# A change to a kernel

A Trainium2 kernel in raw Bass. Each change is traced through the code before it is run; then its result is given, and at the end why.

## The inputs

From the reference program:

~~~python
D_MODEL = 2048
BATCH = 1
SEQ = 256
DEPTH = 1
N_META = 16
D_ATTN = D_MODEL // 2
N_HEADS_SB = 16
HEAD_DIM_SB = D_ATTN // N_HEADS_SB
D_POOL = D_MODEL // 4
POOL_WINDOWS = (2, 4, 8, 16)
N_POOL_GROUPS = len(POOL_WINDOWS)
POOL_GROUP_DIM = D_POOL // N_POOL_GROUPS
D_CONV = D_MODEL // 4
CONV_WIDTH = 31
D_MIX = D_ATTN + D_POOL + D_CONV
D_IN_PROJ = 3 * D_ATTN + D_POOL + 2 * D_CONV
D_FF = ((8 * D_MODEL + 3 * 256 - 1) // (3 * 256)) * 256
BLOCK_Q = 128
EPS = 1e-6
kernel_name = "hybrid_stickbreak_pool_conformer_trunk"
_drawn_inputs = setup_inputs
def setup_inputs(seed: int = 0) -> dict:
    key = jax.random.key(seed)
    ks = jax.random.split(key, 20)
    f32 = jnp.float32
    def nrm(k, shape, scale):
        return jax.random.normal(k, shape, f32) * scale
    def gain(k, shape):
        return 1.0 + 0.05 * jax.random.normal(k, shape, f32)
    return {
        "x": nrm(ks[0], (BATCH, SEQ, D_MODEL), 1.0),
        "meta_tokens": nrm(ks[1], (N_META, D_MODEL), 1.0),
        "pre_mix_g": gain(ks[2], (DEPTH, D_MODEL)),
        "w_in": nrm(ks[3], (DEPTH, D_MODEL, D_IN_PROJ), D_MODEL ** -0.5),
        "w_pool": nrm(ks[4], (DEPTH, N_POOL_GROUPS, POOL_GROUP_DIM, POOL_GROUP_DIM), POOL_GROUP_DIM ** -0.5),
        "pool_scale": gain(ks[5], (DEPTH, D_POOL)),
        "w_dw": nrm(ks[6], (DEPTH, CONV_WIDTH, D_CONV), CONV_WIDTH ** -0.5),
        "b_dw": nrm(ks[7], (DEPTH, D_CONV), 0.02),
        "conv_ln_g": gain(ks[8], (DEPTH, D_CONV)),
        "conv_ln_b": nrm(ks[9], (DEPTH, D_CONV), 0.02),
        "w_pw": nrm(ks[10], (DEPTH, D_CONV, D_CONV), D_CONV ** -0.5),
        "mix_out_g": gain(ks[11], (DEPTH, D_MIX)),
        "w_out": nrm(ks[12], (DEPTH, D_MIX, D_MODEL), D_MIX ** -0.5),
        "post_mix_g": gain(ks[13], (DEPTH, D_MODEL)),
        "pre_ffn_g": gain(ks[14], (DEPTH, D_MODEL)),
        "w_gate": nrm(ks[15], (DEPTH, D_MODEL, D_FF), D_MODEL ** -0.5),
        "w_up": nrm(ks[16], (DEPTH, D_MODEL, D_FF), D_MODEL ** -0.5),
        "w_down": nrm(ks[17], (DEPTH, D_FF, D_MODEL), D_FF ** -0.5),
        "post_ffn_g": gain(ks[18], (DEPTH, D_MODEL)),
    }
def setup_inputs(seed=0):
    import zlib
    import numpy as np
    out = dict(_drawn_inputs(seed))
    spreads = {}
    factors = {'pool_scale': 2.684, 'b_dw': 3.513, 'conv_ln_b': 7.02}
    for name, (base, spread) in spreads.items():
        noise = np.random.default_rng([zlib.crc32(name.encode()), seed]).standard_normal(out[name].shape)
        drawn = base * np.exp(spread * noise) if base else spread * noise
        out[name] = __import__('jax').numpy.asarray(drawn.astype(out[name].dtype))
    for name, factor in factors.items():
        out[name] = (out[name] * factor).astype(out[name].dtype)
    return out
~~~

## The kernel

This version passes the check below. Parts that the changes do not touch are left out, as marked.

~~~python
from contextlib import ExitStack
import concourse.bass as bass
from concourse import mybir
F32 = mybir.dt.float32
F32R = mybir.dt.float32r
ALU = mybir.AluOpType
ACT = mybir.ActivationFunctionType
AX = mybir.AxisListType
P = 128
EPS = 1e-6
NEG = -1e30
WSLOTS = 4
CK = 4
BLK = 256
DCOLS = 512
LAG = 3
WARM_LOAD, WARM_ROWS, WARM_PARTS, WARM_FFN = 26, 10, 4, 30
POOL_TILES = 2
def build_trunk(nc, x, meta, pre_mix_g, w_in, w_pool, pool_scale, w_dw, b_dw, conv_ln_g, conv_ln_b, w_pw,
                mix_out_g, w_out, post_mix_g, pre_ffn_g, w_gate, w_up, w_down, post_ffn_g, out):
    _, SEQ, D = x.shape
    META = meta.shape[0]
    TOK = META + SEQ
    NQ = SEQ // P
    KT = D // P
    TAPS, DC = w_dw.shape[1], w_dw.shape[2]
    NPG, PG = w_pool.shape[1], w_pool.shape[2]
    DP = NPG * PG
    DA = D - DP - DC
    DH = 64
    FF = w_gate.shape[2]
    FT = FF // P
    CT = DC // P
    PT = DP // P
    KPAD = 3 * P
    GROUPS = DA // BLK
    HPG = BLK // DH
    assert NQ == 2 and P < TOK - P and TOK <= KPAD and PG == P
    Q_CONV = 0
    Q_POOL = Q_CONV + 4 * CK
    Q_ATT = Q_POOL + 2 * CK
    PER_G = 3 * CK
    Q_OUT = Q_ATT + GROUPS * PER_G
    FIRST = 5
    NOB = D // BLK
    Q_FFN = Q_OUT + NOB * CK
    NFB = FF // BLK
    Q_DOWN = Q_FFN + 2 * CK * NFB
    DN = D // DCOLS
    DCH = FT // 2
    SC = (Q_ATT + PER_G)
    C_POOL, C_A, C_GATE = 3 * DA, 3 * DA + DP, 3 * DA + DP + DC
    def attn_at(n):
        g, h = n // HPG, n % HPG
        if g == GROUPS - 1:
            return Q_OUT + 1 + h + h // 2
        return SC + PER_G * g + 1 + 2 * h
    NH = GROUPS * HPG
    HEAD_AT = {attn_at(n): n for n in range(NH)}
    VT_AT = {SC + PER_G * g - 1: g for g in range(GROUPS)}
    Q_TAPS = Q_POOL + CK
    VT = CT - POOL_TILES
    VEC_AT, TURN_AT = 3, 4
    PE_MIX = Q_POOL + 12
    PE_SSP = Q_POOL + 16
    PE_LNM = Q_TAPS + TAPS - 1
    PE_LNV = PE_LNM + 4
    PE_PW = PE_LNV + 9
    PE_SSC = PE_PW + 6
    PE_SSA = Q_OUT + 12
# ... lines 71 to 73 left out
    OC = CK // 2
# ... lines 75 to 77 left out
    T_AT = {Q_OUT + OC * n + OC - 1 + 4: j for n, (part, j) in enumerate(out_parts) if part == "attn"}
    Y_AT = {(at if j < NOB - 1 else Q_FFN - 1 + 4): j for at, j in T_AT.items()}
    OUT_PIECES = [(0, slice(0, D // 8)), (0, slice(D // 8, D // 2)), (0, slice(D // 2, D)),
                  (1, slice(0, D // 2)), (1, slice(D // 2, D))]
    with ExitStack() as ctx:
        top = [(nc.sbuf_base + 63) // 64 * 64]
        def place(nbytes):
            at = top[0]
            top[0] += nbytes
            return at
        def sb_at(name, shape, dt, at):
            return nc.alloc_sbuf_tensor_at(name, shape, dt, offset=at)
        CE = CK * BLK
# ... lines 91 to 105 left out
        a_c = place(4 * 1152)
        cst = sb_at("cst", [P, 1152], F32, a_c)
        a_ff = place(4 * FT * 2 * SEQ)
        ffn = sb_at("ffn", [P, FT, 2, SEQ], F32R, a_ff)
        AR = (FT - KT) * 2 * SEQ
        arena = sb_at("arena", [P, AR], F32, a_ff + 4 * KT * 2 * SEQ)
        assert top[0] <= nc.sbuf_usable_end
        def carve(tensor, at, *dims):
            n = 1
            for d in dims:
                n *= d
            ap = tensor[:, at:at + n]
            if len(dims) == 2:
                ap = ap.rearrange("p (a b) -> p a b", a=dims[0])
            if len(dims) == 3:
                ap = ap.rearrange("p (a b c) -> p a b c", a=dims[0], b=dims[1])
            return ap, at + n
        ident, c = carve(cst, 0, P)
        ones, c = carve(cst, c, P)
        NV = 4 * KT + PT + 3 * CT
        NB = NV - KT
        vec, c = carve(cst, c, NV)
        dw, c = carve(cst, c, TAPS * CT)
# ... lines 129 to 136 left out
        V_PRE, V_MIX, V_POST, V_FFN = 0, KT, 2 * KT, 3 * KT
        V_PS, V_BDW = 4 * KT, 4 * KT + PT
        V_LNG, V_LNB = V_BDW + CT, V_BDW + 2 * CT
# ... lines 140 to 145 left out
        GP = TAPS - 1
        SM = TOK - META + (TOK - P) + (TOK - 2 * P)
        S0, S1, S2 = 0, TOK - META, TOK - META + TOK - P
        glu, c = carve(arena, 0, CT, GP + TOK)
        xsm = arena[:, c:c + D]
        cy, c = carve(arena, c, CT, SEQ)
        mf, c = carve(arena, c, CT, SEQ)
        mask, c = carve(arena, c, SM)
        negtri, c = carve(arena, c, P)
        negones, c = carve(arena, c, P)
        rside, c = carve(arena, c, SEQ)
        ra, c = carve(arena, c, SEQ)
        qb, kb, vb, vT = [None] * 2, [None] * 2, [None] * 2, [None] * 2
        grow, e = carve(arena, c, P)
        vrow, e = carve(arena, e, P)
        drow, e = carve(arena, e, P)
        a_s, e = carve(arena, e, 2, TOK)
# ... lines 163 to 167 left out
        vT[0], c = carve(arena, c, 3, BLK)
        over = c
        qb[1], c = carve(arena, c, 2, SEQ)
        kb[1], c = carve(arena, c, 2, KPAD)
        vb[1], c = carve(arena, c, 2, KPAD)
        vT[1], c = carve(arena, c, 3, BLK)
        zm, c = carve(arena, c, 2, SM)
        lg, c = carve(arena, c, SM)
        sp, c = carve(arena, c, 2, SM)
        wt, c = carve(arena, c, 4, SM)
        assert c <= AR
        ptmp, c = carve(arena, c, POOL_TILES, SEQ)
        xr, e = carve(arena, over, 3, D)
        assert e <= c
        pu, e = carve(arena, over, PT, TOK)
        pw0, e = carve(arena, e, PT, TOK)
        pw1, e = carve(arena, e, PT, TOK)
        pooled, e = carve(arena, e, PT, SEQ)
# ... lines 186 to 194 left out
        ps = ctx.enter_context(nc.psum_tensor("ps", [P, 8, 512], F32))
        def sem(name):
            return ctx.enter_context(nc.semaphore(name))
        slot_free = sem("slot_free")
        raw_landed = [sem(f"raw_landed{s}") for s in range(WSLOTS)]
        hi_done, lo_done, chunks_used = sem("hi_done"), sem("lo_done"), sem("chunks_used")
        x_landed = [sem(f"x_landed{m}") for m in range(3)]
        grow_landed, vec_landed, sw_landed, gbc_landed, stored = (
            sem("grow_landed"), sem("vec_landed"), sem("sw_landed"), sem("gbc_landed"), sem("stored"))
        const_step, const_ready, pads_ready, pads0, lg_done = (
            sem("const_step"), sem("const_ready"), sem("pads_ready"), sem("pads0"), sem("lg_done"))
        ss_dve, ss_act, r0_done, xs_dve, xs_act = (
            sem("ss_dve"), sem("ss_act"), sem("r0_done"), sem("xs_dve"), sem("xs_act"))
        grow_turned, grow_done, vec_turned, vec_done, u_made, xt_made, xt_kept, u_hi, u_lo = (
            sem("grow_turned"), sem("grow_done"), sem("vec_turned"), sem("vec_done"), sem("u_made"), sem("xt_made"),
            sem("xt_kept"), sem("u_hi"), sem("u_lo"))
        a_kept, gate_sig, glu_done, tap_done = sem("a_kept"), sem("gate_sig"), sem("glu_done"), sem("tap_done")
        pu_kept, pool_step, mix_made, pm_done, ssp_made, rp_done, pn_done, pool_hi, pool_lo = (
# ... lines 213 to 219 left out
            sem("v_kept"), sem("q_kept"), sem("k_kept"), sem("vt_made"), sem("vt_kept"))
        z_made, zm_done, log_step, sp_done, sum_made, lw_done, wt_done, o_made, o_sq, o_hi, o_acc, o_lo = (
            sem(n) for n in ("z_made", "zm_done", "log_step", "sp_done", "sum_made", "lw_done", "wt_done", "o_made",
                             "o_sq", "o_hi", "o_acc", "o_lo"))
        ssa_made, ra_done, t_done, y_done, y_sq, y_gain, y_acc = (
            sem(n) for n in ("ssa_made", "ra_done", "t_done", "y_done", "y_sq", "y_gain", "y_acc"))
        tiles_added, pool_tap = sem("tiles_added"), sem("pool_tap")
        ssy_made, r1_done, th_done, h2_done, h2_hi, h2_lo, h2_sq, h2_acc, ss2_made, r2_done, rows_made, rows_kept = (
            sem(n) for n in ("ssy_made", "r1_done", "th_done", "h2_done", "h2_hi", "h2_lo", "h2_sq", "h2_acc",
                             "ss2_made", "r2_done", "rows_made", "rows_kept"))
        gs_done, silu_done, us_done, p_done, f_hi, f_lo, low_kept, g_whole, u_whole = (
            sem(n) for n in ("gs_done", "silu_done", "us_done", "p_done", "f_hi", "f_lo", "low_kept", "g_whole",
                             "u_whole"))
        down_free, dsq_done, f_done, sst_done, rd_done, res_done = (
            sem(n) for n in ("down_free", "dsq_done", "f_done", "sst_done", "rd_done", "res_done"))
        def tiles(w):
            return w.rearrange("a (kt p) n -> p (a kt) n", p=P)
# ... lines 237 to 240 left out
        def _(sp_eng):
            sp_eng.dma_start(xr[0:META, 2, :], meta).then_inc(x_landed[2], 16)
            for m in range(NQ):
                sp_eng.dma_start(xr[:, m, :], x[0, m * P:(m + 1) * P, :]).then_inc(x_landed[m], 16)
            sp_eng.dma_start(grow[0:KT, :], pre_mix_g.rearrange("a (c p) -> (a c) p", p=P)).then_inc(grow_landed, 16)
            def load(src, kt, n0, q, slot, kts=CK, cols=BLK, wait=True):
                if wait:
                    sp_eng.wait_ge(lo_done, q - WSLOTS + 1)
                    if not isinstance(q, int):
                        sp_eng.sem_inc(slot_free, 1)
                sp_eng.dma_start(raw[:, slot, :].rearrange("p (k n) -> p k n", k=kts),
                                 src[:, kt:kt + kts, bass.ds(n0, cols)]).then_inc(raw_landed[slot], 16)
            for i in range(2):
                for b, col in enumerate((C_A, C_GATE)):
# ... lines 255 to 282 left out
            for n, (m, cols) in enumerate(OUT_PIECES):
                sp_eng.wait_ge(res_done, n + 1)
                sp_eng.dma_start(out_v[:, m, cols], f_acc[:, m, cols]).then_inc(stored, 16)
            sp_eng.wait_ge(stored, 16 * len(OUT_PIECES))
        @block.gpsimd
        def _(pool):
            pool.memset(ident, 0.0).then_inc(const_step, 1)
            pool.memset(ones, 1.0).then_inc(const_step, 1)
            pool.memset(eps, EPS).then_inc(const_step, 1)
            pool.memset(negtri, -1.0).then_inc(const_step, 1)
            pool.memset(negones, -1.0).then_inc(const_step, 1)
            pool.memset(mask, 0.0).then_inc(const_step, 1)
            pool.wait_ge(const_step, 6)
            pool.affine_select(ident, ident, [[-1, P]], ALU.not_equal, 1.0, base=0,
                               channel_multiplier=1).then_inc(const_ready, 1)
            pool.affine_select(negtri, negtri, [[-1, P]], ALU.is_ge, 0.0, base=0,
                               channel_multiplier=1).then_inc(const_ready, 1)
            for at, n, base in ((S0, P - META, META), (S1, P, 0), (S2, TOK - 2 * P, 0)):
                pool.affine_select(mask[:, at:at + n], mask[:, at:at + n], [[1, n]], ALU.is_gt, NEG, base=base,
                                   channel_multiplier=-1).then_inc(const_ready, 1)
            at = 0
            for v in (mix_out_g, post_mix_g, pre_ffn_g, pool_scale, b_dw, conv_ln_g, conv_ln_b):
                n = v.shape[1] // P
                pool.dma_start(vrow[at:at + n, :], v.rearrange("a (c p) -> (a c) p", p=P)).then_inc(vec_landed, 16)
                at += n
            pool.dma_start(drow[0:TAPS * CT, :], w_dw.rearrange("a w (c p) -> (a w c) p", p=P)).then_inc(vec_landed, 16)
            pool.dma_start(wpl, w_pool.rearrange("a g c d -> c (a g) d")).then_inc(sw_landed, 16)
            pool.dma_start(wpw, w_pw.rearrange("a (c p) n -> p (a c) n", p=P)).then_inc(sw_landed, 16)
            pool.memset(glu[:, :, 0:GP], 0.0).then_inc(pads_ready, 1)
            pool.wait_ge(glu_done, 2)
            pool.memset(kb[0][:, :, TOK:KPAD], 0.0).then_inc(pads0, 1)
            pool.memset(vb[0][:, :, TOK:KPAD], 0.0).then_inc(pads0, 1)
            def taps(ws):
                for w in ws:
                    tap = dw[:, w * CT + VT:(w + 1) * CT].rearrange("p (t o) -> p t o", o=1)
                    if w:
                        pool.wait_ge(pool_tap, 2 * w)
                    pool.tensor_tensor(ptmp, glu[:, VT:CT, META + w:META + w + SEQ],
                                       tap.to_broadcast([P, POOL_TILES, SEQ]), ALU.mult).then_inc(pool_tap, 1)
                    bias = vec[:, V_BDW + VT:V_BDW + CT].rearrange("p (t o) -> p t o", o=1)
                    before = cy[:, VT:CT, :] if w else bias.to_broadcast([P, POOL_TILES, SEQ])
                    pool.wait_ge(pool_tap, 2 * w + 1)
                    pool.tensor_tensor(cy[:, VT:CT, :], ptmp, before, ALU.add).then_inc(pool_tap, 1)
            pool.wait_ge(vec_done, 2)
            pool.wait_ge(pads_ready, 1)
            taps(range(0, TAPS // 2))
            pool.wait_ge(pm_done, NPG + 1)
            pool.tensor_tensor(sq4[:, 0:2, :], sq4[:, 0:2, :], sq4[:, 2:4, :], ALU.add).then_inc(tiles_added, 1)
            pool.wait_ge(tiles_added, 1)
            pool.tensor_tensor(sq4[:, 0, :], sq4[:, 0, :], sq4[:, 1, :], ALU.add).then_inc(tiles_added, 1)
            pool.wait_ge(pn_done, PT)
            pool.memset(kb[1][:, :, TOK:KPAD], 0.0).then_inc(pads_ready, 1)
            pool.memset(vb[1][:, :, TOK:KPAD], 0.0).then_inc(pads_ready, 1)
            taps(range(TAPS // 2, TAPS))
            def add_tiles(src, n):
                pool.tensor_tensor(sq4[:, 0:2, :], src[:, 0:2, :], src[:, 2:4, :], ALU.add).then_inc(tiles_added, 1)
                pool.wait_ge(tiles_added, 2 * n - 1)
                pool.tensor_tensor(sq4[:, 0, :], sq4[:, 0, :], sq4[:, 1, :], ALU.add).then_inc(tiles_added, 1)
            pool.wait_ge(ssp_made, 1)
            pool.wait_ge(tap_done, TAPS * VT)
            pool.wait_ge(pool_tap, 2 * TAPS)
            add_tiles(cy, 2)
            pool.wait_ge(ln_sq, 1)
            add_tiles(sq4, 3)
            pool.wait_ge(oc_done, 2)
            add_tiles(sq4, 4)
            acc2 = accy.rearrange("p a t -> p (a t)")
            for j in range(1, NOB):
                pool.wait_ge(h2_sq, j + 1)
                if j >= 2:
                    pool.wait_ge(h2_acc, j - 1)
                pool.tensor_tensor(acc2, sqh[:, 0, :] if j == 1 else acc2, sqh[:, j, :], ALU.add).then_inc(h2_acc, 1)
        def hi_view(ap):
            return ap.bitcast(F32)
        @block.scalar
        def _(act):
            def split_hi(q, slot, turn):
                act.wait_ge(raw_landed[slot], 16 * (turn + 1))
                if not isinstance(q, int) or q >= WSLOTS:
                    act.wait_ge(chunks_used, q - WSLOTS + 1)
                act.activation(w_hi[:, slot, :], raw[:, slot, :], ACT.Copy).then_inc(hi_done, 1)
            def split(q):
                split_hi(q, q % WSLOTS, q // WSLOTS)
            step = [0]
            def inv_rms(dst, src, n, done):
                act.activation(dst, src, ACT.Ln, bias=eps[0:dst.shape[0]], scale=1.0 / n).then_inc(log_step, 1)
                step[0] += 1
                act.wait_ge(log_step, step[0])
                act.activation(dst, dst, ACT.Exp, scale=-0.5).then_inc(done, 1)
            act.preload_act_table_set("natural_log_exp_and_others")
            act.wait_ge(const_step, 6)
            act.wait_ge(x_landed[2], 16)
            act.activation(xsm[0:META], xr[0:META, 2, :], ACT.Square, accum_out=ss0[0:META, 2:3]).then_inc(ss_act, 1)
            act.wait_ge(ss_act, 1)
            inv_rms(r0[0:META, 2:3], ss0[0:META, 2:3], D, r0_done)
            act.wait_ge(r0_done, 1)
            act.activation(xsm[0:META], xr[0:META, 2, :], ACT.Copy, scale=r0[0:META, 2:3]).then_inc(xs_act, 1)
            act.wait_ge(x_landed[1], 16)
            act.activation(xs[:, 1, 0:D // 2], xr[:, 1, 0:D // 2], ACT.Square, accum_out=ss0[:, 1:2]).then_inc(ss_act, 1)
            act.wait_ge(ss_dve, 3)
            inv_rms(r0[:, 0:2], ss0[:, 0:2], D, r0_done)
            act.wait_ge(r0_done, 2)
            act.activation(xs[:, 1, 0:D // 2], xr[:, 1, 0:D // 2], ACT.Copy, scale=r0[:, 1:2]).then_inc(xs_act, 1)
            act.wait_ge(grow_turned, 1)
            act.copy(vec[:, 0:KT], ps[:, 0, 0:KT]).then_inc(grow_done, 1)
            act.wait_ge(grow_done, 1)
            for kt in range(KT):
                act.wait_ge(u_made, kt + 1)
                act.activation(u[:, kt, 0, :], ps[:, 4 + kt % 4, 0:TOK], ACT.Copy,
                               scale=vec[:, V_PRE + kt:V_PRE + kt + 1]).then_inc(u_hi, 1)
                if kt % CK == CK - 1:
                    split(kt // CK)
            def soft(n):
                act.wait_ge(zm_done, n + 1)
                if n >= 1:
                    act.wait_ge(sp_done, n)
                act.activation(lg, zm[:, n % 2], ACT.Abs).then_inc(log_step, 1)
                step[0] += 1
                act.wait_ge(log_step, step[0])
                act.activation(lg, lg, ACT.Exp, scale=-1.0).then_inc(log_step, 1)
                step[0] += 1
                act.wait_ge(log_step, step[0])
                act.activation(lg, lg, ACT.Ln, bias=1.0).then_inc(lg_done, 1)
            def weights(n):
                act.wait_ge(lw_done, n + 1)
                act.activation(wt[:, n % 4], wt[:, n % 4], ACT.Exp).then_inc(wt_done, 1)
            def head_pair_out(n):
                kt = n // 2
                o = ps[:, 7, (kt % 2) * SEQ:(kt % 2 + 1) * SEQ]
                act.wait_ge(o_made, kt + 1)
                if kt >= 1:
                    act.wait_ge(o_acc, kt)
                act.activation(sq_o, o, ACT.Square).then_inc(o_sq, 1)
                act.activation(ffn[:, kt, 0, :], o, ACT.Copy, scale=vec[:, V_MIX + kt:V_MIX + kt + 1]).then_inc(o_hi, 1)
            def y_squares(j):
                act.wait_ge(y_done, j + 1)
                if j >= 2:
                    act.wait_ge(y_acc, j - 1)
                act.activation(sqy[:, j % 2], y[:, 2 * j:2 * j + 2, :], ACT.Square).then_inc(y_sq, 1)
            def y_gains(j):
                act.wait_ge(y_sq, j + 1)
                for kt in (2 * j, 2 * j + 1):
                    act.activation(y[:, kt, :], y[:, kt, :], ACT.Copy,
                                   scale=vec[:, V_POST + kt:V_POST + kt + 1]).then_inc(y_gain, 1)
            for q in range(WSLOTS, Q_FFN + CK):
                if q < Q_FFN + CK - 1:
                    split(q)
                e = q - 4
                if q == VEC_AT + LAG:
                    act.wait_ge(vec_turned, 1)
                    act.copy(vec[:, KT:NV], ps[:, 7, 0:NB]).then_inc(vec_done, 1)
                    act.copy(dw, ps[:, 7, P:P + TAPS * CT]).then_inc(vec_done, 1)
                if 0 <= q - LAG - TURN_AT < NOB:
                    j = q - LAG - TURN_AT
                    act.wait_ge(xt_made, j + 1)
                    if j == 0:
                        act.wait_ge(u_made, KT)
                    act.copy(xT[:, 2 * j:2 * j + 2, :],
                             ps[:, 4 + j % 4, :].rearrange("p (a t) -> p a t", a=2)).then_inc(xt_kept, 1)
# ... lines 442 to 457 left out
                if Q_ATT <= e < Q_OUT:
                    g, b = (e - Q_ATT) // PER_G, (e - Q_ATT) % PER_G
                    if b % CK == CK - 1:
                        act.wait_ge(chunks_used, e + 1)
                        if b < CK:
                            if g == 1:
                                act.wait_ge(pads_ready, 3)
                            if g >= 2:
                                act.wait_ge(vt_made, g - 1)
# ... lines 467 to 484 left out
                if q - 5 in HEAD_AT:
                    weights(HEAD_AT[q - 5])
                if q - 3 in HEAD_AT:
                    soft(HEAD_AT[q - 3])
                if q - 7 in HEAD_AT and HEAD_AT[q - 7] % 2:
                    head_pair_out(HEAD_AT[q - 7])
                if q == PE_MIX + LAG:
                    act.wait_ge(mix_made, 1)
                    for g in range(NPG):
                        act.activation(mf[:, g, :], ps[:, 5 + g // 2, (g % 2) * SEQ:(g % 2 + 1) * SEQ], ACT.Copy,
                                       scale=vec[:, V_PS + g:V_PS + g + 1]).then_inc(pm_done, 1)
                    act.wait_ge(pm_done, NPG)
                    act.activation(sq4, mf, ACT.Square).then_inc(pm_done, 1)
# ... lines 498 to 503 left out
                if q == PE_LNM + LAG + 1:
                    act.wait_ge(ln_cent, CT)
                    act.activation(sq4, cy, ACT.Square).then_inc(ln_sq, 1)
                if q == PE_LNV + LAG:
                    act.wait_ge(lnv_made, 1)
                    act.wait_ge(pn_done, PT)
                    inv_rms(rside, ps[:, 0, 0:SEQ], DC, ln_r)
                if q == PE_LNV + LAG + 2:
                    act.wait_ge(ln_y, CT)
                    act.wait_ge(pool_lo, 1)
                    for t in range(CT):
                        act.activation(mf[:, t, :], cy[:, t, :], ACT.Silu,
                                       bias=vec[:, V_LNB + t:V_LNB + t + 1]).then_inc(ln_act, 1)
                    act.preload_act_table_set("natural_log_exp_and_others")
                if q == PE_PW + LAG + 1:
                    act.wait_ge(pw_made, 2)
                    act.copy(cy, ps[:, 0:2, :].rearrange("p b (c t) -> p (b c) t", c=2)).then_inc(oc_done, 1)
                    act.activation(sq4, ps[:, 0:2, :].rearrange("p b (c t) -> p (b c) t", c=2),
                                   ACT.Square).then_inc(oc_done, 1)
# ... lines 523 to 539 left out
            def keep_rows(n):
                c, m = n // NQ, n % NQ
                act.wait_ge(rows_made, n + 1)
                act.wait_ge(th_done, m * NOB // 2 + c + 1)
                act.copy(h2rows[:, m, c * DCOLS:(c + 1) * DCOLS], ps[:, 3 + n % 3, :]).then_inc(rows_kept, 1)
# ... lines 545 to 561 left out
            def keep_low(i, b, end):
                act.wait_ge(chunks_used, i * 2 * CK + end)
                if b:
                    act.wait_ge(p_done, i)
                    act.wait_ge(f_hi, i)
                else:
                    act.wait_ge(silu_done, i)
                act.copy(tmp_ffn[:, 2 * b, :].rearrange("p (a t) -> p a t", a=2),
                         ps[:, 6 * b:6 * b + 2, SEQ:2 * SEQ]).then_inc(low_kept, 1)
            def silu(i):
                act.wait_ge(gs_done, i + 1)
                act.activation(tmp_ffn[:, 1, :], tmp_ffn[:, 0, :], ACT.Silu).then_inc(silu_done, 1)
# ... lines 574 to 618 left out
        def _(dve):
            def split_lo(q, slot):
                dve.wait_ge(hi_done, q + 1)
                dve.tensor_tensor(w_lo[:, slot, :], raw[:, slot, :], hi_view(w_hi[:, slot, :]),
                                  ALU.subtract).then_inc(lo_done, 1)
            def split(q):
                split_lo(q, q % WSLOTS)
# ... lines 626 to 632 left out
            dve.wait_ge(ss_act, 2)
            dve.tensor_tensor(ss0[:, 1:2], ss0[:, 1:2], sst[:, 0:1], ALU.add).then_inc(ss_dve, 1)
            dve.wait_ge(r0_done, 2)
            for m, n in ((0, 0), (0, 1), (1, 1)):
                half = slice(n * D // 2, (n + 1) * D // 2)
                dve.tensor_scalar(xs[:, m, half], xr[:, m, half], r0[:, m:m + 1], None, ALU.mult).then_inc(xs_dve, 1)
            for kt in range(KT):
                dve.wait_ge(u_hi, kt + 1)
                dve.scalar_tensor_tensor(u[:, kt, 1, :], ps[:, 4 + kt % 4, 0:TOK], vec[:, V_PRE + kt:V_PRE + kt + 1],
                                         hi_view(u[:, kt, 0, :]), ALU.mult, ALU.subtract).then_inc(u_lo, 1)
                if kt % CK == CK - 1:
                    split(kt // CK)
            def masked(n):
                dve.wait_ge(z_made, n + 1)
                dve.tensor_tensor(zm[:, n % 2], ps[:, 5 + n % 2, 0:SM], mask, ALU.add).then_inc(zm_done, 1)
            def softplus(n):
                dve.wait_ge(lg_done, n + 1)
                dve.scalar_tensor_tensor(sp[:, n % 2], zm[:, n % 2], 0.0, lg, ALU.max, ALU.add).then_inc(sp_done, 1)
            def log_weights(n):
                dve.wait_ge(sum_made, n + 1)
                if n >= 4:
                    dve.wait_ge(o_made, n // 2 - 1)
                dve.scalar_tensor_tensor(wt[:, n % 4], ps[:, 5 + n % 2, 0:SM], 0.0, mask,
                                         ALU.min, ALU.add).then_inc(lw_done, 1)
            def head_pair_out(n):
                kt = n // 2
                dve.wait_ge(o_hi, kt + 1)
                dve.scalar_tensor_tensor(ffn[:, kt, 1, :], ps[:, 7, (kt % 2) * SEQ:(kt % 2 + 1) * SEQ],
                                         vec[:, V_MIX + kt:V_MIX + kt + 1], hi_view(ffn[:, kt, 0, :]),
                                         ALU.mult, ALU.subtract).then_inc(o_lo, 1)
                dve.wait_ge(o_sq, kt + 1)
                if kt == 0:
                    dve.tensor_copy(acc_o, sq_o).then_inc(o_acc, 1)
                else:
                    dve.wait_ge(o_acc, kt)
                    dve.tensor_tensor(acc_o, acc_o, sq_o, ALU.add).then_inc(o_acc, 1)
            def both(r):
                return r.rearrange("p (a t) -> p a t", a=1).to_broadcast([P, 2, SEQ])
            def add_squares(j):
                dve.wait_ge(y_sq, j + 1)
                if j == 0:
                    dve.tensor_copy(accy, sqy[:, 0]).then_inc(y_acc, 1)
                else:
                    dve.wait_ge(y_acc, j)
                    dve.tensor_tensor(accy, accy, sqy[:, j % 2], ALU.add).then_inc(y_acc, 1)
            def input_lo(j):
                for kt in (2 * j, 2 * j + 1):
                    dve.wait_ge(h2_hi, kt + 1)
                    dve.scalar_tensor_tensor(u[:, kt, 1, 0:SEQ], xT[:, kt, :], vec[:, V_FFN + kt:V_FFN + kt + 1],
                                             hi_view(u[:, kt, 0, 0:SEQ]), ALU.mult, ALU.subtract).then_inc(h2_lo, 1)
            for q in range(WSLOTS, Q_FFN + CK):
                if q < Q_FFN + CK - 1:
# ... lines 685 to 690 left out
                    head_pair_out(HEAD_AT[q - 7])
                for i in range(2):
                    if q - 4 == Q_CONV + 2 * i * CK + 2 * CK - 1:
                        dve.wait_ge(a_kept, i + 1)
                        dve.wait_ge(gate_sig, i + 1)
                        dve.tensor_tensor(glu[:, 2 * i:2 * i + 2, GP:GP + TOK], a_s, sg, ALU.mult).then_inc(glu_done, 1)
                w = q - Q_TAPS
                if 0 <= w < TAPS:
                    if w == 0:
                        dve.wait_ge(vec_done, 2)
                        dve.wait_ge(pads_ready, 1)
                        dve.wait_ge(glu_done, 2)
                    for t in range(VT):
                        src = glu[:, t, META + w:META + w + SEQ]
                        tap = dw[:, w * CT + t:w * CT + t + 1]
                        if w == 0:
                            dve.tensor_scalar(cy[:, t, :], src, tap, vec[:, V_BDW + t:V_BDW + t + 1],
                                              ALU.mult, ALU.add).then_inc(tap_done, 1)
                        else:
                            dve.wait_ge(tap_done, (w - 1) * VT + t + 1)
                            dve.scalar_tensor_tensor(cy[:, t, :], src, tap, cy[:, t, :],
                                                     ALU.mult, ALU.add).then_inc(tap_done, 1)
                if q - 3 in HEAD_AT:
                    softplus(HEAD_AT[q - 3])
                if q == Q_POOL + 2 * CK + LAG + 1:
                    dve.wait_ge(pu_kept, 2)
                    src = pu
                    for n in range(NPG):
                        d = 1 << n
                        lo = 2 * d - 1
                        dst = (pw0, pw1)[n % 2]
                        dve.tensor_tensor(dst[:, n:NPG, lo:TOK], src[:, n:NPG, lo:TOK], src[:, n:NPG, lo - d:TOK - d],
                                          ALU.add).then_inc(pool_step, 1)
                        dve.wait_ge(pool_step, 2 * n + 1)
                        dve.scalar_tensor_tensor(pooled[:, n, :], dst[:, n, META:TOK], 1.0 / (2 * d), pu[:, n, META:TOK],
                                                 ALU.mult, ALU.subtract).then_inc(pool_step, 1)
                        src = dst
                if q == PE_SSP + LAG:
                    dve.wait_ge(rp_done, 1)
                    for t in range(PT):
                        g = V_MIX + DA // P + t
                        dve.scalar_tensor_tensor(mf[:, t, :], mf[:, t, :], vec[:, g:g + 1], rside,
                                                 ALU.mult, ALU.mult).then_inc(pn_done, 1)
                if q == PE_SSP + LAG + 1:
                    dve.wait_ge(pool_hi, 1)
                    at = DA // P
                    dve.tensor_tensor(ffn[:, at:at + PT, 1, :], mf, hi_view(ffn[:, at:at + PT, 0, :]),
                                      ALU.subtract).then_inc(pool_lo, 1)
                if q == PE_LNM + LAG:
                    dve.wait_ge(lnm_made, 1)
                    for t in range(CT):
                        dve.scalar_tensor_tensor(cy[:, t, :], ps[:, 0, 0:SEQ], -1.0 / DC, cy[:, t, :],
                                                 ALU.mult, ALU.add).then_inc(ln_cent, 1)
                if q == PE_LNV + LAG + 1:
                    dve.wait_ge(ln_r, 1)
                    for t in range(CT):
                        dve.scalar_tensor_tensor(cy[:, t, :], cy[:, t, :], vec[:, V_LNG + t:V_LNG + t + 1], rside,
                                                 ALU.mult, ALU.mult).then_inc(ln_y, 1)
                if q == PE_SSC + LAG:
                    dve.wait_ge(rc_done, 1)
# ... lines 751 to 798 left out
            def halves(ap):
                return ap.rearrange("p (a t) -> p a t", a=2)
            def gate_evac(i, end=Q_FFN + CK):
                dve.wait_ge(chunks_used, i * 2 * CK + end)
                dve.wait_ge(low_kept, 2 * i + 1)
                dve.tensor_tensor(halves(tmp_ffn[:, 0, :]), ps[:, 0:2, 0:SEQ], halves(tmp_ffn[:, 0, :]), ALU.add).then_inc(g_whole, 1)
                dve.wait_ge(g_whole, i + 1)
                dve.tensor_tensor(halves(tmp_ffn[:, 0, :]), halves(tmp_ffn[:, 0, :]), both(r2), ALU.mult).then_inc(gs_done, 1)
# ... lines 807 to 861 left out
        def _(pe):
# ... lines 863 to 875 left out
            def pairs(q, slot, kts, fresh, bank, first, last):
                pe.wait_ge(lo_done, q + 1)
                for k, kt in enumerate(kts):
                    if fresh:
                        pe.wait_ge(h2_lo, kt + 1)
                    for m in range(2):
                        at = slice(k * BLK + m * P, k * BLK + (m + 1) * P)
                        pe.matmul(ps[:, bank + m, :].rearrange("p (a t) -> p a t", a=2), w_hi[:, slot, at],
                                  u[:, kt, :, 0:SEQ], start=first and k == 0, stop=False, skip_group_check=True)
                        mm = pe.matmul(ps[:, bank + m, 0:SEQ], w_lo[:, slot, at], u[:, kt, 0, 0:SEQ], start=False,
                                       stop=last and k == len(kts) - 1, skip_group_check=True)
                mm.then_inc(chunks_used, 1)
            def normed(kt, lo=0):
                return u[:, kt, 0, lo:TOK], u[:, kt, 1, lo:TOK]
            def merged(kt):
                return ffn[:, kt, 0, :], ffn[:, kt, 1, :]
            def two(bank):
                return [ps[:, bank, 0:SEQ], ps[:, bank, SEQ:2 * SEQ]]
            def wide(bank):
                return [ps[:, bank, 0:TOK], ps[:, bank + 1, 0:TOK]]
            def column_sums(dst, srcs, made):
                for n, s in enumerate(srcs):
                    mm = pe.matmul(dst, ones, s, start=n == 0, stop=n == len(srcs) - 1)
                mm.then_inc(made, 1)
            def keep_warm(n):
                for _ in range(n):
                    pe.matmul(ps[:, 1, 0:P], ones, ones, start=True, stop=True)
# ... lines 903 to 908 left out
            def turn_rows(kts):
                for kt in kts:
                    if kt in (0, KT // 2):
                        pe.wait_ge(xs_dve, 1 if kt == 0 else 3)
                    if kt == 0:
                        pe.wait_ge(xs_act, 2)
                    if kt >= 4:
                        pe.wait_ge(u_lo, kt - 3)
                    b, cols = 4 + kt % 4, slice(kt * P, (kt + 1) * P)
                    pe.transpose(ps[:, b, 0:META], xsm[0:META, cols], ident[0:META, 0:META])
                    pe.transpose(ps[:, b, META:META + P], xs[:, 0, cols], ident)
                    pe.transpose(ps[:, b, META + P:TOK], xs[:, 1, cols], ident).then_inc(u_made, 1)
# ... lines 921 to 944 left out
            def proj(q0, outs, one_bank=False, lo=0):
                for s in range(CK):
                    early_work(q0 + s)
                    pe.wait_ge(u_lo, (s + 1) * CK)
                    products(q0 + s, s, range(s * CK, (s + 1) * CK), lambda kt: normed(kt, lo), outs,
                             s == 0, s == CK - 1, one_bank)
# ... lines 951 to 962 left out
            def scores(n):
# ... lines 964 to 971 left out
                pe.wait_ge(vt_kept, 2 * (g + 1))
                for k, (at, t0) in enumerate(tiles_of):
                    mm = pe.matmul(z[:, at:at + TOK - t0], kb[g % 2][half, t, k * P:(k + 1) * P],
                                   qb[g % 2][half, t, t0 - META:SEQ], start=k == 0, stop=k == 2, skip_group_check=True)
                mm.then_inc(z_made, 1)
            def later_sums(n):
                z, s = ps[:, 5 + n % 2, :], sp[:, n % 2]
                pe.wait_ge(sp_done, n + 1)
                if n == 0:
                    pe.wait_ge(const_ready, 2)
                pe.matmul(z[:, 0:SM], negtri, s[:, 0:SM], start=False, stop=False, skip_group_check=True)
                pe.matmul(z[:, P - META:SEQ], negones, s[:, S1:S2], start=False, stop=False, skip_group_check=True)
                n2 = SM - S2
                step = S2 - SEQ
                ends = z[:, SEQ - step:SEQ + step].rearrange("p (a t) -> p a t", a=2)[:, :, step - n2:step]
                pe.matmul(ends, negones, s[:, S2:SM].rearrange("p (a t) -> p a t", a=1).to_broadcast([P, 2, n2]),
                          start=False, stop=True, skip_group_check=True).then_inc(sum_made, 1)
            def values(kt):
                g, t = 2 * kt // HPG, 2 * kt % HPG // 2
                pe.wait_ge(wt_done, 2 * kt + 2)
                if kt:
                    pe.wait_ge(o_lo, kt)
                for k, (at, t0) in enumerate(tiles_of):
                    for e in range(2):
                        mm = pe.matmul(ps[e * DH:(e + 1) * DH, 7, t * SEQ + t0 - META:(t + 1) * SEQ],
                                       vT[g % 2][:, k, t * P + e * DH:t * P + (e + 1) * DH],
                                       wt[:, (2 * kt + e) % 4, at:at + TOK - t0], start=k == 0, stop=k == 2,
                                       skip_group_check=True)
                mm.then_inc(o_made, 1)
            def side_work(q):
                if q - 4 in HEAD_AT and HEAD_AT[q - 4] % 2:
# ... lines 1003 to 1007 left out
                if q in VT_AT:
# ... lines 1009 to 1015 left out
                    for m in range(2):
                        for k in range(3):
                            mm = pe.transpose(ps[:, 5 + m, k * P:(k + 1) * P], vb[g % 2][:, m, k * P:(k + 1) * P], ident)
                    mm.then_inc(vt_made, 1)
                if q == PE_MIX:
                    pe.wait_ge(sw_landed, 32)
# ... lines 1022 to 1129 left out
            def ffn_block(q0, bank):
                for s in range(CK):
                    pairs(q0 + s, s, range(s * CK, (s + 1) * CK), False, bank, s == 0, s == CK - 1)
# ... lines 1133 to 1155 left out
_INS = ['x', 'meta_tokens', 'pre_mix_g', 'w_in', 'w_pool', 'pool_scale', 'w_dw', 'b_dw', 'conv_ln_g', 'conv_ln_b',
        'w_pw', 'mix_out_g', 'w_out', 'post_mix_g', 'pre_ffn_g', 'w_gate', 'w_up', 'w_down', 'post_ffn_g']
def kernel(**inputs):
# ... lines 1159 to 1163 left out
    for name in _INS:
        a = np.ascontiguousarray(inputs[name])
        arrays[f"in_{name}"] = a
        args.append(nc.dram_tensor(f"in_{name}", a.shape, mybir.dt.from_np(a.dtype), kind="ExternalInput").ap())
    out = nc.dram_tensor("out", inputs["x"].shape, F32, kind="ExternalOutput").ap()
# ... lines 1169 to 1172 left out
~~~

## The check

Each version is built for the chip and then run in the instruction-level simulator with its race detector on. The run must end, and the outputs must be finite and agree with the reference within bounds. A version can fail by a data race, a semaphore race, a deadlock, NaN or inf, wrong values, a read of memory that it has not written, or a refusal by the build. The simulator fills memory that was never written with NaN and refuses most reads of bytes that still belong to an earlier tile. The race detector takes semaphore waits and drains, with what follows from them, as order. Queue order serves between TensorE's matmuls and transposes, except in the row-tile case below; on another engine it does not order a compute instruction's write after an earlier compute instruction's read, whatever the distance. It also counts as data races, when nothing orders them, two engines on one PSUM bank and 32-partition quadrant, reads included; two matmuls from different row tiles of one tiling mode into one bank and quadrant; and two Pool instructions in which different Q7 cores both read or both write the same 16 partitions, the cores being counted from each operand's start partition. A wait on an engine's compute instruction covers its earlier compute instructions. Most reads of SBUF or PSUM bytes last written under another tensor's name are refused, padding included.

## Change 1, to the kernel above

~~~diff
--- before.py
+++ after.py
@@ -15,7 +15,6 @@
 DCOLS = 512
 LAG = 3
 WARM_LOAD, WARM_ROWS, WARM_PARTS, WARM_FFN = 26, 10, 4, 30
-POOL_TILES = 2
 def build_trunk(nc, x, meta, pre_mix_g, w_in, w_pool, pool_scale, w_dw, b_dw, conv_ln_g, conv_ln_b, w_pw,
                 mix_out_g, w_out, post_mix_g, pre_ffn_g, w_gate, w_up, w_down, post_ffn_g, out):
     _, SEQ, D = x.shape
@@ -59,7 +58,15 @@
     HEAD_AT = {attn_at(n): n for n in range(NH)}
     VT_AT = {SC + PER_G * g - 1: g for g in range(GROUPS)}
     Q_TAPS = Q_POOL + CK
-    VT = CT - POOL_TILES
+    TAP_FROM, TAP_BUSY = 3 * CK, SC + 1
+    POOL_AT = Q_POOL + 2 * CK + LAG + 1
+    TAP_ORDER = [(w, t) for pair in range(CT // 2) for w in range(TAPS) for t in (2 * pair, 2 * pair + 1)]
+    TAPS_AT, n_taps = {}, 0
+    for q in range(TAP_FROM, SC + PER_G + 2):
+        many = 0 if q in (POOL_AT, POOL_AT + 1) else 4 if q < TAP_BUSY else 3
+        TAPS_AT[q] = range(n_taps, min(n_taps + many, len(TAP_ORDER)))
+        n_taps = TAPS_AT[q].stop
+    assert n_taps == len(TAP_ORDER)
     VEC_AT, TURN_AT = 3, 4
     PE_MIX = Q_POOL + 12
     PE_SSP = Q_POOL + 16
@@ -109,6 +116,7 @@
         ffn = sb_at("ffn", [P, FT, 2, SEQ], F32R, a_ff)
         AR = (FT - KT) * 2 * SEQ
         arena = sb_at("arena", [P, AR], F32, a_ff + 4 * KT * 2 * SEQ)
+        arena_r = sb_at("arena_r", [P, AR], F32R, a_ff + 4 * KT * 2 * SEQ)
         assert top[0] <= nc.sbuf_usable_end
         def carve(tensor, at, *dims):
             n = 1
@@ -153,6 +161,8 @@
         mask, c = carve(arena, c, SM)
         negtri, c = carve(arena, c, P)
         negones, c = carve(arena, c, P)
+        negtri_r, _ = carve(arena_r, c, P)
+        negones_r, c = carve(arena_r, c + P, P)
         rside, c = carve(arena, c, SEQ)
         ra, c = carve(arena, c, SEQ)
         qb, kb, vb, vT = [None] * 2, [None] * 2, [None] * 2, [None] * 2
@@ -171,12 +181,13 @@
         kb[1], c = carve(arena, c, 2, KPAD)
         vb[1], c = carve(arena, c, 2, KPAD)
         vT[1], c = carve(arena, c, 3, BLK)
+        sp_hi, _ = carve(arena_r, c, 2, SM)
         zm, c = carve(arena, c, 2, SM)
         lg, c = carve(arena, c, SM)
+        sp_lo, _ = carve(arena_r, c, 2, SM)
         sp, c = carve(arena, c, 2, SM)
         wt, c = carve(arena, c, 4, SM)
         assert c <= AR
-        ptmp, c = carve(arena, c, POOL_TILES, SEQ)
         xr, e = carve(arena, over, 3, D)
         assert e <= c
         pu, e = carve(arena, over, PT, TOK)
@@ -203,6 +214,7 @@
             sem("grow_landed"), sem("vec_landed"), sem("sw_landed"), sem("gbc_landed"), sem("stored"))
         const_step, const_ready, pads_ready, pads0, lg_done = (
             sem("const_step"), sem("const_ready"), sem("pads_ready"), sem("pads0"), sem("lg_done"))
+        signs_rounded, sp_hi_done, sp_lo_done = sem("signs_rounded"), sem("sp_hi_done"), sem("sp_lo_done")
         ss_dve, ss_act, r0_done, xs_dve, xs_act = (
             sem("ss_dve"), sem("ss_act"), sem("r0_done"), sem("xs_dve"), sem("xs_act"))
         grow_turned, grow_done, vec_turned, vec_done, u_made, xt_made, xt_kept, u_hi, u_lo = (
@@ -223,7 +235,7 @@
                              "o_sq", "o_hi", "o_acc", "o_lo"))
         ssa_made, ra_done, t_done, y_done, y_sq, y_gain, y_acc = (
             sem(n) for n in ("ssa_made", "ra_done", "t_done", "y_done", "y_sq", "y_gain", "y_acc"))
-        tiles_added, pool_tap = sem("tiles_added"), sem("pool_tap")
+        tiles_added = sem("tiles_added")
         ssy_made, r1_done, th_done, h2_done, h2_hi, h2_lo, h2_sq, h2_acc, ss2_made, r2_done, rows_made, rows_kept = (
             sem(n) for n in ("ssy_made", "r1_done", "th_done", "h2_done", "h2_hi", "h2_lo", "h2_sq", "h2_acc",
                              "ss2_made", "r2_done", "rows_made", "rows_kept"))
@@ -309,23 +321,12 @@
             pool.dma_start(wpl, w_pool.rearrange("a g c d -> c (a g) d")).then_inc(sw_landed, 16)
             pool.dma_start(wpw, w_pw.rearrange("a (c p) n -> p (a c) n", p=P)).then_inc(sw_landed, 16)
             pool.memset(glu[:, :, 0:GP], 0.0).then_inc(pads_ready, 1)
+            pool.wait_ge(const_ready, 2)
+            pool.tensor_copy(negtri_r, negtri).then_inc(signs_rounded, 1)
+            pool.tensor_copy(negones_r, negones).then_inc(signs_rounded, 1)
             pool.wait_ge(glu_done, 2)
             pool.memset(kb[0][:, :, TOK:KPAD], 0.0).then_inc(pads0, 1)
             pool.memset(vb[0][:, :, TOK:KPAD], 0.0).then_inc(pads0, 1)
-            def taps(ws):
-                for w in ws:
-                    tap = dw[:, w * CT + VT:(w + 1) * CT].rearrange("p (t o) -> p t o", o=1)
-                    if w:
-                        pool.wait_ge(pool_tap, 2 * w)
-                    pool.tensor_tensor(ptmp, glu[:, VT:CT, META + w:META + w + SEQ],
-                                       tap.to_broadcast([P, POOL_TILES, SEQ]), ALU.mult).then_inc(pool_tap, 1)
-                    bias = vec[:, V_BDW + VT:V_BDW + CT].rearrange("p (t o) -> p t o", o=1)
-                    before = cy[:, VT:CT, :] if w else bias.to_broadcast([P, POOL_TILES, SEQ])
-                    pool.wait_ge(pool_tap, 2 * w + 1)
-                    pool.tensor_tensor(cy[:, VT:CT, :], ptmp, before, ALU.add).then_inc(pool_tap, 1)
-            pool.wait_ge(vec_done, 2)
-            pool.wait_ge(pads_ready, 1)
-            taps(range(0, TAPS // 2))
             pool.wait_ge(pm_done, NPG + 1)
             pool.tensor_tensor(sq4[:, 0:2, :], sq4[:, 0:2, :], sq4[:, 2:4, :], ALU.add).then_inc(tiles_added, 1)
             pool.wait_ge(tiles_added, 1)
@@ -333,14 +334,12 @@
             pool.wait_ge(pn_done, PT)
             pool.memset(kb[1][:, :, TOK:KPAD], 0.0).then_inc(pads_ready, 1)
             pool.memset(vb[1][:, :, TOK:KPAD], 0.0).then_inc(pads_ready, 1)
-            taps(range(TAPS // 2, TAPS))
             def add_tiles(src, n):
                 pool.tensor_tensor(sq4[:, 0:2, :], src[:, 0:2, :], src[:, 2:4, :], ALU.add).then_inc(tiles_added, 1)
                 pool.wait_ge(tiles_added, 2 * n - 1)
                 pool.tensor_tensor(sq4[:, 0, :], sq4[:, 0, :], sq4[:, 1, :], ALU.add).then_inc(tiles_added, 1)
             pool.wait_ge(ssp_made, 1)
-            pool.wait_ge(tap_done, TAPS * VT)
-            pool.wait_ge(pool_tap, 2 * TAPS)
+            pool.wait_ge(tap_done, TAPS * CT)
             add_tiles(cy, 2)
             pool.wait_ge(ln_sq, 1)
             add_tiles(sq4, 3)
@@ -403,6 +402,8 @@
                 step[0] += 1
                 act.wait_ge(log_step, step[0])
                 act.activation(lg, lg, ACT.Ln, bias=1.0).then_inc(lg_done, 1)
+                act.wait_ge(sp_done, n + 1)
+                act.activation(sp_hi[:, n % 2], sp[:, n % 2], ACT.Copy).then_inc(sp_hi_done, 1)
             def weights(n):
                 act.wait_ge(lw_done, n + 1)
                 act.activation(wt[:, n % 4], wt[:, n % 4], ACT.Exp).then_inc(wt_done, 1)
@@ -648,6 +649,10 @@
             def softplus(n):
                 dve.wait_ge(lg_done, n + 1)
                 dve.scalar_tensor_tensor(sp[:, n % 2], zm[:, n % 2], 0.0, lg, ALU.max, ALU.add).then_inc(sp_done, 1)
+            def softplus_lo(n):
+                dve.wait_ge(sp_hi_done, n + 1)
+                dve.tensor_tensor(sp_lo[:, n % 2], sp[:, n % 2], hi_view(sp_hi[:, n % 2]),
+                                  ALU.subtract).then_inc(sp_lo_done, 1)
             def log_weights(n):
                 dve.wait_ge(sum_made, n + 1)
                 if n >= 4:
@@ -694,25 +699,27 @@
                         dve.wait_ge(a_kept, i + 1)
                         dve.wait_ge(gate_sig, i + 1)
                         dve.tensor_tensor(glu[:, 2 * i:2 * i + 2, GP:GP + TOK], a_s, sg, ALU.mult).then_inc(glu_done, 1)
-                w = q - Q_TAPS
-                if 0 <= w < TAPS:
-                    if w == 0:
+                for n in TAPS_AT.get(q, ()):
+                    w, t = TAP_ORDER[n]
+                    if n == 0:
                         dve.wait_ge(vec_done, 2)
                         dve.wait_ge(pads_ready, 1)
+                        dve.wait_ge(glu_done, 1)
+                    if n == 2 * TAPS:
                         dve.wait_ge(glu_done, 2)
-                    for t in range(VT):
-                        src = glu[:, t, META + w:META + w + SEQ]
-                        tap = dw[:, w * CT + t:w * CT + t + 1]
-                        if w == 0:
-                            dve.tensor_scalar(cy[:, t, :], src, tap, vec[:, V_BDW + t:V_BDW + t + 1],
-                                              ALU.mult, ALU.add).then_inc(tap_done, 1)
-                        else:
-                            dve.wait_ge(tap_done, (w - 1) * VT + t + 1)
-                            dve.scalar_tensor_tensor(cy[:, t, :], src, tap, cy[:, t, :],
-                                                     ALU.mult, ALU.add).then_inc(tap_done, 1)
+                    src = glu[:, t, META + w:META + w + SEQ]
+                    tap = dw[:, w * CT + t:w * CT + t + 1]
+                    if w == 0:
+                        dve.tensor_scalar(cy[:, t, :], src, tap, vec[:, V_BDW + t:V_BDW + t + 1],
+                                          ALU.mult, ALU.add).then_inc(tap_done, 1)
+                    else:
+                        dve.wait_ge(tap_done, n - 1)
+                        dve.scalar_tensor_tensor(cy[:, t, :], src, tap, cy[:, t, :],
+                                                 ALU.mult, ALU.add).then_inc(tap_done, 1)
                 if q - 3 in HEAD_AT:
                     softplus(HEAD_AT[q - 3])
-                if q == Q_POOL + 2 * CK + LAG + 1:
+                    softplus_lo(HEAD_AT[q - 3])
+                if q == POOL_AT:
                     dve.wait_ge(pu_kept, 2)
                     src = pu
                     for n in range(NPG):
@@ -975,17 +982,20 @@
                                    qb[g % 2][half, t, t0 - META:SEQ], start=k == 0, stop=k == 2, skip_group_check=True)
                 mm.then_inc(z_made, 1)
             def later_sums(n):
-                z, s = ps[:, 5 + n % 2, :], sp[:, n % 2]
-                pe.wait_ge(sp_done, n + 1)
+                z = ps[:, 5 + n % 2, :]
+                pe.wait_ge(sp_lo_done, n + 1)
                 if n == 0:
-                    pe.wait_ge(const_ready, 2)
-                pe.matmul(z[:, 0:SM], negtri, s[:, 0:SM], start=False, stop=False, skip_group_check=True)
-                pe.matmul(z[:, P - META:SEQ], negones, s[:, S1:S2], start=False, stop=False, skip_group_check=True)
+                    pe.wait_ge(signs_rounded, 2)
                 n2 = SM - S2
                 step = S2 - SEQ
                 ends = z[:, SEQ - step:SEQ + step].rearrange("p (a t) -> p a t", a=2)[:, :, step - n2:step]
-                pe.matmul(ends, negones, s[:, S2:SM].rearrange("p (a t) -> p a t", a=1).to_broadcast([P, 2, n2]),
-                          start=False, stop=True, skip_group_check=True).then_inc(sum_made, 1)
+                for s in (sp_hi[:, n % 2], sp_lo[:, n % 2]):
+                    pe.matmul(z[:, 0:SM], negtri_r, s[:, 0:SM], start=False, stop=False, skip_group_check=True)
+                for k, s in enumerate((sp_hi[:, n % 2], sp_lo[:, n % 2])):
+                    pe.matmul(z[:, P - META:SEQ], negones_r, s[:, S1:S2], start=False, stop=False, skip_group_check=True)
+                    mm = pe.matmul(ends, negones_r, s[:, S2:SM].rearrange("p (a t) -> p a t", a=1).to_broadcast([P, 2, n2]),
+                                   start=False, stop=k == 1, skip_group_check=True)
+                mm.then_inc(sum_made, 1)
             def values(kt):
                 g, t = 2 * kt // HPG, 2 * kt % HPG // 2
                 pe.wait_ge(wt_done, 2 * kt + 2)
~~~

### Trace

1. The diff, hunk by hunk.
   - `POOL_TILES` goes. `TAP_FROM`, `TAP_BUSY`, `POOL_AT`, `TAP_ORDER` and `TAPS_AT` schedule all conv taps on DVE.
   - `arena_r` is an F32R tensor over the arena's bytes.
   - `negtri_r` and `negones_r` take 256 new columns.
   - `sp_hi` sits on `zm`'s bytes and `sp_lo` on `sp`'s; `ptmp` goes.
   - Semaphores `signs_rounded`, `sp_hi_done` and `sp_lo_done` appear; `pool_tap` goes.
   - Pool loses `taps`, gains two copies, and waits `tap_done >= TAPS * CT`.
   - ACT `soft(n)` gains a wait on `sp_done` and a copy into `sp_hi`.
   - DVE gains `softplus_lo`, and its tap loop is rewritten.
   - PE `later_sums` does six F32R matmuls in place of three.

2. Constants. DA = 1024, GROUPS = 4, HPG = 4, Q_POOL = 16, Q_ATT = 24, PER_G = 12, SC = 36, Q_OUT = 72, KT = 16, FT = 44. SM = 256 + 144 + 16 = 416. `attn_at` for heads 0 to 3 gives 37, 39, 41, 43, and head 4 is at 49.

3. Does the tap schedule cover 31 × 4 = 124 taps? TAP_FROM = 12, TAP_BUSY = 37, POOL_AT = 28, and the range is 12 to 49. Trips 12 to 36 less 28 and 29 are 23, giving 92. The remaining 32 at three a trip end at q = 47. The assert holds.

4. Are the tap inputs ready? DVE makes glu half 0 at q - 4 = 7, so q = 11, and half 1 at q = 19. Tap 0 runs at q = 12 after `glu_done` 1, `vec_done` 2 and `pads_ready` 1. Tap 62 falls at q = 27 and waits `glu_done` 2. The previous tap on the same tile is n - 2, whose completion makes the count n - 1, which is exactly the wait `tap_done, n - 1`. The chain is ordered.

5. Which waits left with Pool's `taps`? They were `vec_done` 2, `pads_ready` 1 and the `pool_tap` chain. The first two guarded only tap operands, and DVE now holds them. Pool's read of `cy` in `add_tiles(cy, 2)` is covered by `tap_done` 124.

6. Does the arena fit? `xsm` does not advance `c`. glu 1208, cy 1024, mf 1024, mask 416, signs 256 + 256, rside and ra 512 make 4696. The first q/k/v/vT set appears to take 2816 (partly left out), as the second does; zm, lg, sp and wt take 9 × 416 = 3744. The sum is 14072 against AR = 28 × 512 = 14336. `xr` needs 6144 from `over`, with 6560 there. It fits.

7. Names. `negtri_r` and `negones_r` are written by Pool under `arena_r` after `const_ready` 2 and the earlier `const_step` 6, and read by PE under the same name after `signs_rounded` 2. `sp_hi` is written by ACT and read by DVE through a bitcast of the same tensor, then by PE. `sp` is written and read under `arena` before `sp_lo` overwrites it. Each read follows a write under its own name.

8. Is the in-place overlay ordered? ACT's write of `sp_hi[n % 2]` over `zm[n % 2]` follows `sp_done` n + 1, after DVE's last read of `zm`; ACT's own Abs read is closed by `log_step`. DVE's `sp_lo` write follows `sp_hi_done`, after ACT's read of `sp`. `masked(n + 2)` waits for `z_made` n + 3, from a PE instruction behind `later_sums(n)` if the PE order in the left-out lines is the natural one. TensorE matmuls complete in program order, as the Trainium skill's TensorE page states, so that wait covers the old reads of `sp_hi`. No race shows.

9. `later_sums` shapes: step = 400 - 256 = 144, `ends` cuts columns 112 to 400 into two runs of 144 and takes the last 16 of each, matching `[P, 2, 16]`. Both operands are F32R in SBUF, as the other split products use. All output stays inside one bank.

10. Can the new ACT wait be met? In `soft(n)`, ACT now stands at `act.wait_ge(sp_done, n + 1)` until DVE runs `softplus(n)`. `softplus(n)` needs `lg_done` n + 1, which ACT issues on the line before, so that pair alone does not lock. Both sit in trip q with q - 3 = attn_at(n).

11. What comes before `softplus` in DVE's trip? After the left-out lines stands `head_pair_out(HEAD_AT[q - 7])`, then the glu product, the taps, and only then `softplus(HEAD_AT[q - 3])`. DVE `head_pair_out` starts with `dve.wait_ge(o_hi, kt + 1)`, then waits `o_sq`. Both semaphores are raised in ACT's `head_pair_out`. ACT's order within a trip is `weights` (q - 5), `soft` (q - 3), then `head_pair_out` (q - 7).

12. Is there a trip with both? Trip 40: soft(0), q - 7 = 33, no head. Trip 42: soft(1), 35, none. Trip 44: soft(2), q - 7 = 37 is head 0, even, so ACT has no pair output. Trip 46: q - 3 = 43 is head 3, and q - 7 = 39 is head 1, odd. Both occur.

13. Trip 46 by hand. ACT does its split, `weights` for 41 (head 2), then soft(3): Abs, Exp, Ln, and halts at `sp_done >= 4`. Before this, softplus(0), (1) and (2) ran in trips 40, 42 and 44, so `sp_done` is 3. DVE in trip 46 reaches `head_pair_out(1)` with kt = 0 and waits `o_hi >= 1`. The count is 0, since ACT's first `head_pair_out` is the one for head 1, in trip 46, behind soft(3). ACT waits for DVE's softplus(3); DVE waits for ACT's head_pair_out(1).

14. Could a left-out line break the cycle? The guard of DVE's pair output is left out, but `o_lo` gains one per kt and `values` counts it so; the printed index q - 7 and kt = n // 2 fit only the odd-head guard ACT uses. Before the change, soft(3) needed only `zm_done` 4 and `sp_done` 3, so ACT went on to its pair output and released DVE. The new wait is what closes the ring. Engine queues of ACT and DVE are strict FIFO, so neither instruction can be passed.

15. Weighing. Taps, space, names and overlays close. The ring in trip 46 holds on any schedule and comes before the norm and FFN stages, so no later fault can be met first. The forecast is a hang at head 3's softplus.

Verdict before the run: it deadlocks (chance of passing: 4 in 100).

### Result

The version deadlocked.

~~~text
DeadlockException: Deadlock detected!
simulate(): machine quiescent with 62 timeline(s) still parked — deadlock:
  core 0 I-1201: parked on SemWait { wait: SyncWait { sync_type: semaphore, id: 173, ant_name: Some("sp_done"), wait_mode: sem_ge_imm, wait_value: Some(4), wait_reg: None }, receive_overhead_ns: 8 }
  core 0 I-186: parked on SemWait { wait: SyncWait { sync_type: semaphore, id: 106, ant_name: Some("lo_done"), wait_mode: sem_ge_reg, wait_value: None, wait_reg: Some("SP_tmp_183") }, receive_overhead_ns: 0 }
  core 0 I-2579: parked on SemWait { wait: SyncWait { sync_type: semaphore, id: 179, ant_name: Some("o_hi"), wait_mode: sem_ge_imm, wait_value: Some(1), wait_reg: None }, receive_overhead_ns: 7 }
[cut]
~~~

## Trying a fix

Steps 10 to 14 found this ring: I-1201, parked on `sp_done` for 4, is ACT at the end of soft(3), and I-2579, parked on `o_hi` for 1, is DVE in its `head_pair_out(1)`. I-186, on `lo_done`, trails behind them. The message is cut. The copy must follow ACT's pair output.

~~~diff
--- before.py
+++ after.py
@@ -403,4 +403,5 @@
                 act.wait_ge(log_step, step[0])
                 act.activation(lg, lg, ACT.Ln, bias=1.0).then_inc(lg_done, 1)
+            def softplus_hi(n):
                 act.wait_ge(sp_done, n + 1)
                 act.activation(sp_hi[:, n % 2], sp[:, n % 2], ACT.Copy).then_inc(sp_hi_done, 1)
@@ -490,4 +491,6 @@
                 if q - 7 in HEAD_AT and HEAD_AT[q - 7] % 2:
                     head_pair_out(HEAD_AT[q - 7])
+                if q - 3 in HEAD_AT:
+                    softplus_hi(HEAD_AT[q - 3])
                 if q == PE_MIX + LAG:
                     act.wait_ge(mix_made, 1)
~~~

ACT now raises `o_hi` and `o_sq` before it waits for `sp_done`, so DVE can leave its pair output, run `softplus` and meet `softplus_lo`. Trips 46, 58 and 70 all have this pattern. The copy still follows DVE's last read of `zm`. The remaining risk is a left-out PE order that puts a needed `values` behind `later_sums`, or a fault in the overlays that the hang hid; both seem small. Chance of passing: 84 in 100.

The patched version passed the check.

The run confirms that the copy behind ACT's pair output breaks the ring; the patched version was not run on a chip. The patch cures the fault and keeps the whole change, giving up only the copy's place ahead of the pair output. "The copy must follow ACT's pair output" is too strong: DVE's `softplus` above its own pair output would also break it. The forecast's doubt about PE order was a guess at left-out lines.

## Why change 1 failed

The deciding rule comes from the code and the Trainium skill's TensorE page: a wait blocks what follows it on its engine, and the ScalarE and VectorE queues are strict FIFO, so a chip would hang too (not run).

Before the change `soft(3)` asked only for `zm_done` 4 and `sp_done` 3, both reachable without DVE's pair output of that trip, so ACT went on to its own pair output and released DVE.

The trace in hindsight. The forecast was right, by the real cause. Step 13 decided it.

Step 15 is false in "comes before the norm and FFN stages": the pool norm runs at `PE_SSP + LAG` = 35, ahead of trip 46. The conv norm, at `PE_LNM + LAG` = 53, does follow.

Step 14 inferred the guard of DVE's pair output from left-out lines; the parked pair bears it out, since a DVE pair output already at head 0 would have held `softplus(2)` and left ACT waiting for `sp_done` 3, not 4. Step 8 assumed the PE order from left-out lines. Step 6 took the first q/k/v/vT set at 2816 columns, partly left out.

The patched version passes with the overlay, the tap schedule and the F32R sums unchanged, which settles those doubts for the check.

To carry over. When a wait on another engine's result is added inside a helper, list what each of the two engines issues before and after it in the same loop trip. Test each kind of trip in which another exchange between them, running the opposite way, shares that trip. A ring can also run across trips or through a third engine, so follow the waits there too.
